# A change to a kernel

A Trainium2 kernel in Tile. Each change is traced through the code before it is run; then its result is given, and at the end why.

## The inputs

From the reference program:

~~~python
D_MODEL = 2048
BATCH = 1
SEQ = 256
DEPTH = 2
HEAD_DIM = 128
D_MIX = D_MODEL
N_HEADS_A = 10
N_HEADS_B = 6
N_HEADS_C = 8
N_HEADS_D = 8
IDX_HEADS = 16
IDX_DIM = 64
TOPK_MAX = 256
DILATED = ((128, 1), (512, 4), (2048, 16))
BLOCK = 128
ROPE_THETA = 10000.0
EPS = 1e-6
A_Q = N_HEADS_A * HEAD_DIM
IDX_Q = IDX_HEADS * IDX_DIM
B_W = N_HEADS_B * HEAD_DIM
C_W = N_HEADS_C * HEAD_DIM
D_W = N_HEADS_D * HEAD_DIM
SPLIT0 = (A_Q, HEAD_DIM, HEAD_DIM, IDX_Q, IDX_DIM, IDX_HEADS, B_W, B_W, B_W, D_MIX)
SPLIT1 = (C_W, C_W, C_W, D_W, D_W, D_W, N_HEADS_D, D_MIX)
IN0 = sum(SPLIT0)
IN1 = sum(SPLIT1)
F32 = jnp.float32
DEPTH_2 = 1
GDN_HEADS = 8
GDN_HEAD_DIM = 128
GDN_WIDTH = GDN_HEADS * GDN_HEAD_DIM
GDN_CONV = 4
GDN_CHUNK = 64
RWKV_HEAD_DIM = 64
RWKV_HEADS = 16
RWKV_WIDTH = RWKV_HEADS * RWKV_HEAD_DIM
RWKV_DECAY_LORA = 96
RWKV_ICLR_LORA = 96
RWKV_SHIFT_COLS = 3 * RWKV_WIDTH + RWKV_DECAY_LORA + RWKV_ICLR_LORA
RWKV_LN_EPS = 64e-5
S5_GROUP = 16
S5_WIDTH = 1024
def setup_inputs(seed=0):
    out = dict(first_inputs(seed))
    for name, value in second_inputs(seed + 1).items():
        if name != "x":
            out[name + "_2"] = value
    return out
def setup_inputs(seed=0):
    import zlib
    import numpy as np
    out = dict(_drawn_inputs(seed))
    spreads = {}
    factors = {}
    for name, (base, spread) in spreads.items():
        noise = np.random.default_rng([zlib.crc32(name.encode()), seed]).standard_normal(out[name].shape)
        drawn = base * np.exp(spread * noise) if base else spread * noise
        out[name] = __import__('jax').numpy.asarray(drawn.astype(out[name].dtype))
    for name, factor in factors.items():
        out[name] = (out[name] * factor).astype(out[name].dtype)
    return out
~~~

## The kernel

This version passes the check below. Parts that the changes do not touch are left out, as marked.

~~~python
from contextlib import ExitStack
import numpy as np
import concourse.bass as bass
import concourse.tile as tile
from concourse import mybir
from concourse.masks import make_identity
F32 = mybir.dt.float32
F32R = mybir.dt.float32r
AF = mybir.ActivationFunctionType
ALU = mybir.AluOpType
AX = mybir.AxisListType
PSUM = bass.MemoryType.PSUM
DRAM = bass.MemoryType.DRAM
D = 2048
S = 256
KT = 16
EPS = 1e-6
NEG = -1.0e30
MARK = -3.0e38
LAT = dict(small=12.0, turn=2.5, bc=8.5, fd=10.0, fb=1.2, fh=0.8, z=0.3, sm=8.85, pt=1.42, st=6.0, ix=0.55, top=9.0, s5=11.0, inv=34.0, pr=1.3,
           prz=1.6, feat=15.0, prod=2.2, c1=1.25, c3=1.3, gn=11.0, sc=6.5, conv=22.5, ln=4.1, rw=2.3, rb=9.0, gp=1.0,
           kt=1.0, gu=3.25, gc=1.3, gR=1.5, go=1.0, gg=7.2)
class Flow:
    def __init__(self, K, gen, ring):
        self.K, self.gen, self.ring, self.turn = K, gen, ring, 0
        self.ready, self.done, self.count = K.clock, False, 0
    def step(self):
        K = self.K
        keep = K.ring, K.turn
        K.ring, K.turn = self.ring, self.turn
# ... lines 31 to 40 left out
        K.ring, K.turn = keep
class Parts(tuple):
    def __new__(cls, both):
        self = super().__new__(cls, (both[:, :, 0], both[:, :, 1]))
        self.both = both
        return self
class Ker:
# ... lines 48 to 50 left out
        self.after = self.hook = lambda: None
        self.ahead, self.order = lambda kc: None, []
        self.pc = self.pool("const", 1)
# ... lines 54 to 59 left out
        self.pd = self.pool("dr", 1, space=DRAM)
        self.consts()
    def pool(self, name, bufs, es=None, **k):
        return (es or self.es).enter_context(self.tc.tile_pool(name=name, bufs=bufs, **k))
    def t(self, pool, shape, tag, dt=F32, **k):
        self.n += 1
        return pool.tile(list(shape), dt, tag=tag, name=f"{tag}_{self.n}", **k)
    def ps(self):
        i = self.ring[self.turn % len(self.ring)]
        self.turn += 1
        return self.t(self.pm[i], [128, 512], f"ps{i}")
    def drain(self, f, count=1 << 30):
        while not f.done and f.count < count:
            f.step()
    def dbg(self, name, ap):
        if name in self.a:
            self.nc.sync.dma_start(self.a[name], ap)
    def cload(self, name, shape=None, src=None):
        t = self.t(self.pc, shape or self.a[name].shape, name)
        self.nc.scalar.dma_start(t, src if src is not None else self.a[name])
        return t
    def consts(self):
        nc = self.nc
        self.ident = self.t(self.pc, [128, 128], "ident")
        make_identity(nc, self.ident)
        self.ones = self.t(self.pc, [128, 128], "ones")
        nc.gpsimd.memset(self.ones, 1.0)
        self.mhalf = self.t(self.pc, [128, 64], "mhalf")
        nc.gpsimd.memset(self.mhalf, -0.5)
        with self.tc.high_priority(offset=40000):
            warm = self.t(self.pc, [128, 1], "warm")
            self.act(warm, self.mhalf[:, 0:1], AF.Tanh)
            self.dummies(self.ident, 8)
    def dummies(self, m, n):
        p = self.t(self.pm[1], [128, 512], "ps1")
        for _ in range(n):
            self.nc.tensor.matmul(p[:, 0:128], self.ident, m, start=True, stop=True)
    def tt(self, out, a, b, op, eng=None):
        return (eng or self.nc.vector).tensor_tensor(out=out, in0=a, in1=b, op=op)
    def stt(self, out, a, s, b, op0, op1, **k):
        return self.nc.vector.scalar_tensor_tensor(out=out, in0=a, scalar=s, in1=b, op0=op0, op1=op1, **k)
    def ts(self, out, a, s1, s2, op0, op1=None, eng=None, **k):
        e = eng or self.nc.vector
        if op1 is None:
            return e.tensor_scalar(out=out, in0=a, scalar1=s1, scalar2=None, op0=op0, **k)
        return e.tensor_scalar(out=out, in0=a, scalar1=s1, scalar2=s2, op0=op0, op1=op1, **k)
    def act(self, out, a, f, **k):
        return self.nc.scalar.activation(out=out, in_=a, func=f, **k)
    def mm(self, out, l, r, st=True, sp=True, **k):
        n = int(np.prod(r.shape[1:])) / 2.4
        self.clock += n if r.dtype == F32R else 4 * n * l.shape[0] / 128
        i = self.nc.tensor.matmul(out, l, r, start=st, stop=sp, **k)
        self.last = i.ins
        return i
    def tr(self, out, a):
        self.clock += 4 * a.shape[0] / 2.4
        return self.nc.tensor.transpose(out, a, self.ident)
    def flow(self, gen, ring):
        f = Flow(self, gen, ring)
        self.flows.append(f)
        return f
    def tick(self):
        for f in list(self.flows):
            while not f.done and f.ready <= self.clock:
                f.step()
    def rsqrt(self, out, a, n):
        self.nc.gpsimd.tensor_tensor(out=out, in0=a, in1=self.mhalf[:, 0:n], op=ALU.pow)
    def split(self, h, l, src, scale=None):
        if scale is None:
            i = self.nc.scalar.copy(h, src)
            j = self.tt(l, src, h.bitcast(F32), ALU.subtract)
        else:
            i = self.act(h, src, AF.Copy, scale=scale)
            j = self.stt(l, src, scale, h.bitcast(F32), ALU.mult, ALU.subtract)
        return [i.ins, j.ins]
    def linked(self):
        es = ExitStack()
        for i in self.order:
            es.enter_context(self.tc.issue_after(i))
        return es
    KC = 2
    HP, HPE = 5000, 4600
    def weights(self, w, blocks, nk=KT, pool=None, KC=KC):
        runs, off = [], 0
        for c0, n in [r for b in blocks for r in (b if isinstance(b, list) else [b])]:
            if runs and runs[-1][0] + runs[-1][1] == c0:
                runs[-1][1] += n
            else:
                runs.append([c0, n, off])
            off += n
        for kc in range(0, nk, KC):
          self.ahead(kc)
          with self.tc.high_priority(offset=self.HP), self.linked():
            raw = self.t(self.pw, [128, KC, off], "raw", bufs=6)
            for c0, n, o in runs:
                d = self.nc.sync.dma_start(
                    raw[:, :, o:o + n],
                    w[kc * 128:(kc + KC) * 128, c0:c0 + n].rearrange("(k p) c -> p k c", p=128))
            h, l = (self.t(pool or self.pw, [128, KC, off], tag, F32R, bufs=8 if pool else 3) for tag in ("wh", "wl"))
            i = self.split(h, l, raw)
            self.lastw = i[1]
          if self.order:
              self.order = [d.ins] + i
          yield kc, h, l
    def projW(self, w, blocks, x, evac, nk=KT, need=None):
        xh, xl = x
        pt = self.t(self.pp, [128, 4, S], "pj")
        for kc, h, l in self.weights(w, blocks, nk):
            for k in range(self.KC):
                kk = kc + k
                o = 0
                for b, blk in enumerate(blocks):
                    n = sum(r[1] for r in blk) if isinstance(blk, list) else blk[1]
                    wh, wl = h[:, k, o:o + n], l[:, k, o:o + n]
                    st = kk == 0 and b % 2 == 0
                    sp = kk == nk - 1
                    kw = dict(skip_group_check=True)
                    self.mm(pt[0:n, b], wh, xh[:, kk], st, False, **kw)
                    self.mm(pt[0:n, b], wh, xl[:, kk], False, False, **kw)
                    self.mm(pt[0:n, b], wl, xh[:, kk], False, sp, **kw)
                    o += n
                    self.tick()
        if self.must is not None:
            self.drain(self.must)
        if need is not None:
            need()
        with self.tc.high_priority(offset=self.HPE):
            evac(pt)
        self.after()
    def projW2(self, w, blocks, x, evac, dst, need=None):
        for o in range(0, len(blocks), 2):
            pt = self.t(self.pp, [128, 2, 2, S], "pj")
            for kc, h, l in self.weights(w, blocks[o:o + 2], KC=4):
                for k in range(4):
                    kk = kc + k
                    for b in range(2):
                        bs = slice(b * 128, b * 128 + 128)
                        self.mm(pt[:, b].rearrange("p a s -> p (a s)"), h[:, k, bs],
                                x.both[:, kk].rearrange("p a s -> p (a s)"), kk == 0, False)
                        self.mm(pt[:, b, 0], l[:, k, bs], x[0][:, kk], False, kk == KT - 1)
                        self.tick()
            if o == 0:
                e = dst()
            with self.tc.high_priority(offset=self.HPE):
                self.nc.scalar.copy(e[:, o:o + 2], pt[:, :, 1])
                self.tt(e[:, o:o + 2], pt[:, :, 0], e[:, o:o + 2], ALU.add)
        if self.must is not None:
            self.drain(self.must)
        if need is not None:
            need()
        with self.tc.high_priority(offset=self.HPE):
            evac(e)
        self.after()
    def projT(self, w, c0, n, x, evac, nk=KT):
        xh, xl = x
        pt = self.t(self.pp, [128, 2, 512], "pj")
        for kc, h, l in self.weights(w, [(c0, n)], nk):
            for k in range(self.KC):
                kk = kc + k
                for t in range(2):
                    ts = slice(t * 128, t * 128 + 128)
                    st, sp = kk == 0, kk == nk - 1
                    self.mm(pt[:, t, 0:n], xh[:, kk, ts], h[:, k, 0:n], st, False)
                    self.mm(pt[:, t, 0:n], xh[:, kk, ts], l[:, k, 0:n], False, False)
                    self.mm(pt[:, t, 0:n], xl[:, kk, ts], h[:, k, 0:n], False, sp)
                    self.tick()
        if self.must is not None:
            self.drain(self.must)
        with self.tc.high_priority(offset=self.HPE):
            evac(pt)
        self.after()
    def projT2(self, w, c0, n, x, evac, pool):
        xh, xl = x
        parts = list(self.weights(w, [(c0, n)], pool=pool))
        for t in range(2):
            ts = slice(t * 128, t * 128 + 128)
            pt = self.t(self.pp, [128, 2, 512], "pj")[:, 0]
            for kc, h, l in parts:
                for k in range(self.KC):
                    kk = kc + k
                    st, sp = kk == 0, kk == KT - 1
                    self.mm(pt[:, 0:n], xh[:, kk, ts], h[:, k, 0:n], st, False)
                    self.mm(pt[:, 0:n], xh[:, kk, ts], l[:, k, 0:n], False, False)
                    self.mm(pt[:, 0:n], xl[:, kk, ts], h[:, k, 0:n], False, sp)
            evac(t, pt)
    def squares(self, xg, g, ss):
        for t in range(2):
            junk = self.t(self.pwk, [128, 512], "junk", bufs=2)
            self.act(junk, xg[:, t], AF.Square, accum_out=ss[:, t, g:g + 1])
    def feed(self, xg, g, x, nw, ss=None):
        if ss is not None:
            self.squares(xg, g, ss)
        for k2 in range(0, 4, 2):
            pt = self.ps().rearrange("p (k s) -> p k s", k=2)
            for k in range(2):
                for t in range(2):
                    self.tr(pt[:, k, t * 128:t * 128 + 128], xg[:, t, (k2 + k) * 128:(k2 + k) * 128 + 128])
            for k in range(2):
                kk = 4 * g + k2 + k
                i = self.split(x[0][:, kk], x[1][:, kk], pt[:, k], nw if isinstance(nw, float) else nw[:, kk:kk + 1])
        return i
    def rstd(self, ss, name, n=D, r=None):
        s1 = self.t(self.pc, [128, 2], name + "s")
        self.nc.vector.tensor_reduce(out=s1, in_=ss, axis=AX.X, op=ALU.add)
        self.ts(s1, s1, 1.0 / n, EPS, ALU.mult, ALU.add)
        r = self.t(self.pc, [128, 2], name) if r is None else r
        self.rsqrt(r, s1, 2)
        return r
    def bcast(self, r, name, o=None):
        o = self.t(self.pc, [128, S], name) if o is None else o
        def steps():
            dgs = []
            for t in range(2):
                dgs.append(self.t(self.pc, [128, 128], "dg", bufs=2))
                self.ts(dgs[t], self.ident, r[:, t:t + 1], None, ALU.mult)
            yield LAT["bc"]
            p = self.ps()
            for t in range(2):
                self.mm(p[:, t * 128:t * 128 + 128], self.ones, dgs[t])
            self.nc.scalar.copy(o, p[:, 0:S])
        self.must = self.flow(steps(), (0, 0, 0, 1))
        return o
    def xtiles(self, tag, pool=None):
        return Parts(self.t(pool or self.px, [128, KT, 2, S], tag, F32R))
    def rope(self, out, pt, nb, hd, C, T, rows=128):
        half = hd // 2
        A = self.t(self.pwk, [128, 4, S], "ropeA", bufs=2)
        B = self.t(self.pwk, [128, 4, S], "ropeB", bufs=2)
        bc = lambda ap, n: ap.unsqueeze(1).to_broadcast([n, nb, S])
        self.tt(A[0:rows, 0:nb], pt[0:rows, 0:nb], bc(C[0:rows], rows), ALU.mult)
        for p in range(0, rows, hd):
            lo, hi = slice(p, p + half), slice(p + half, p + hd)
            self.tt(B[lo, 0:nb], pt[hi, 0:nb], bc(T[hi], half), ALU.mult)
            self.tt(B[hi, 0:nb], pt[lo, 0:nb], bc(T[lo], half), ALU.mult)
        self.tt(out, A[0:rows, 0:nb], B[0:rows, 0:nb], ALU.add)
    def softmax_pair(self, q, ks, vs, bias, scale):
        nc = self.nc
        PT = [None, None]
# ... lines 298 to 301 left out
        for t in range(2):
            nk = 128 * (t + 1)
            z = self.ps()
            for j in range(2):
                self.mm(z[:, j * nk:(j + 1) * nk], q[:, j, t * 128:t * 128 + 128], ks[j][:, 0:nk])
            zb = self.t(self.pwk, [128, 2, 256], "zb", bufs=3)
            c = 2 * t
            for j in range(2):
                nc.vector.tensor_tensor_reduce(
                    out=zb[:, j, 0:nk], in0=z[:, j * nk:(j + 1) * nk], in1=bias(t, j), op0=ALU.add, op1=ALU.max,
                    scale=1.0, scalar=NEG * 4, accum_out=mx[:, c + j:c + j + 1])
            self.ts(mx[:, c:c + 2], mx[:, c:c + 2], -scale, None, ALU.mult)
            for j in range(2):
                self.act(zb[:, j, 0:nk], zb[:, j, 0:nk], AF.Exp, scale=scale, bias=mx[:, c + j:c + j + 1],
                         accum_out=sm[:, c + j:c + j + 1])
            nc.vector.reciprocal(ri[:, c:c + 2], sm[:, c:c + 2])
            for j in range(2):
                self.ts(zb[:, j, 0:nk], zb[:, j, 0:nk], ri[:, c + j:c + j + 1], None, ALU.mult)
# ... lines 320 to 323 left out
    def pv(self, q, p, vs, last):
        l1 = last
        PT = []
# ... lines 327 to 346 left out
        yield
    def gate_proj(self, w, c0, x, y, rbc, yo, need):
        def evac(g):
            def f(pt):
                gt = pt
                th = self.t(self.pwk, [128, 4, S], "ropeB", bufs=self.gb)
                self.tt(gt, pt, rbc.unsqueeze(1).to_broadcast([128, 4, S]), ALU.mult)
                self.act(th, gt, AF.Tanh, scale=0.5)
                self.stt(gt, th, 1.0, gt, ALU.add, ALU.mult)
                sl = slice(4 * g, 4 * g + 4)
                self.tt(gt, gt, y[:, sl], ALU.mult)
                self.split(yo[0][:, sl], yo[1][:, sl], gt, 0.5)
            return f
# ... lines 360 to 362 left out
    def out_proj(self, w, yo, xsrc, xdst, x, nw, ss):
        nc = self.nc
        for g in range(4):
            def evac(pt, g=g):
                xg = self.t(self.pwk, [128, 2, 512], "xg", bufs=2)
                sl = slice(g * 512, g * 512 + 512)
                nc.sync.dma_start(xg, xsrc[:, sl].rearrange("(t p) c -> p t c", p=128))
                self.tt(xg, pt, xg, ALU.add)
                nc.sync.dma_start(xdst[:, sl].rearrange("(t p) c -> p t c", p=128), xg)
                self.feed(xg, g, x, nw, ss)
            self.projT(w, g * 512, 512, yo, evac)
# ... lines 374 to 377 left out
        K.pwk, K.gb = K.pool("evenw", 2, es), 2
# ... lines 379 to 394 left out
        def ev_iq(pt, g):
            if g == 0:
                K.tt(rp, rp, rbc.unsqueeze(1).to_broadcast([128, 4, S]), ALU.mult)
            K.rope(iq[:, 4 * g:4 * g + 4], pt, 4, 64, C2, T2)
        def ev_small(pt):
            K.rope(ka.unsqueeze(1), pt[:, 0:1], 1, 128, C1, T1)
            K.tt(vaT, pt[:, 1], rbc, ALU.mult)
            K.rope(ik[0:64].unsqueeze(1), pt[:, 2:3], 1, 64, C2, T2, rows=64)
            nc.vector.tensor_copy(ik[64:128], ik[0:64])
            K.tt(iwz[0:16], pt[64:80, 2], rbc[64:80], ALU.mult)
        def turn_small():
            yield LAT["small"]
            p = K.ps()
            for t in range(2):
                K.mm(p[:, t * 16:t * 16 + 16], iwz[:, t * 128:t * 128 + 128], K.ident[:, 0:16])
                K.tr(p[:, 256 + t * 128:384 + t * 128], vaT[:, t * 128:t * 128 + 128])
            nc.vector.tensor_copy(iw, p[:, 0:32].rearrange("p (t c) -> p t c", t=2))
            nc.scalar.copy(va, p[:, 256:512].rearrange("p (t c) -> p t c", t=2))
# ... lines 413 to 466 left out
        for dst, o, c0 in ((y, 10, 2640), (kb, 0, 3408)):
# ... lines 468 to 471 left out
            def ev_v(pt, g=g):
                for t in range(2):
                    K.act(vb[:, t, g * 384:g * 384 + 384], pt[:, t, 0:384], AF.Copy, scale=r[:, t:t + 1])
            K.projT(w, 4176 + g * 384, 384, x, ev_v)
        have += [kb, vb]
        K.yt = yo()
        K.gate_proj(w, 4944, x, y, rbc, K.yt, lambda g: K.drain(fl, 2 * g + 2))
        K.drain(fl)
def odd_layer(K, x, rbc, r, yo):
    nc, a = K.nc, K.a
    with ExitStack() as es:
        pl = K.pool("odd", 1, es)
        K.pwk, K.gb = K.pool("oddw", 2, es), 1
# ... lines 485 to 494 left out
        scale = 128 ** -0.5
        def qk(c0, dst):
            for g in range(2):
                K.projW2(w, [(c0 + (4 * g + b) * 128, 128) for b in range(4)], x,
                         lambda pt: K.tt(pt, pt, rbc.unsqueeze(1).to_broadcast([128, 4, S]), ALU.mult),
                         lambda: dst[:, 4 * g:4 * g + 4])
# ... lines 501 to 505 left out
            def ev_c(pt, g=g):
                for t in range(2):
                    K.act(vc[:, t, g * 512:g * 512 + 512], pt[:, t], AF.Copy, scale=r[:, t:t + 1])
# ... lines 509 to 542 left out
            def ev_d(pt, g=g):
                for t in range(2):
                    K.act(vd[:, t, g * 344:g * 344 + 344], pt[:, t, 0:344], AF.Copy, scale=r[:, t:t + 1])
# ... lines 546 to 586 left out
        K.yt = yo()
        K.gate_proj(w, 6152, x, y, rbc, K.yt, lambda g: K.drain(fl, 2 * g - 2))
        K.drain(fl)
def first_block(K):
# ... lines 591 to 596 left out
    py = K.pool("y0", 1, ey)
    def spare(p):
        t = K.t(p, [128, 8192], "y")
        return t[:, 0:4096], t[:, 4096:8192]
    T = {}
    xall, scr = spare(py)
    xgs = [xall[:, 1024 * g:1024 * g + 1024].rearrange("p (t c) -> p t c", t=2) for g in range(4)]
    with K.tc.high_priority(offset=20000):
# ... lines 605 to 628 left out
    K.ahead = ahead
    def hooks():
        ha, hb = spare(py)
        T.update(s5_params(K, ha, hb))
        yield
    rot0 = hooks()
    K.hook = lambda: next(rot0, None)
# ... lines 636 to 640 left out
        K.pwk = K.pool("out0", 2, es)
# ... lines 642 to 649 left out
    K.after = lambda: [next(rot) for _ in range(next(many, 0))]
    odd_layer(K, xt1, rb1, r1, lambda: K.xtiles("y", py1))
    K.close_y = ey.close
    return x1, K.yt, T, prm
MAGIC = 12582912.0
TWO_PI = (6.28125, 0.0019340515136718750, 1.2516975402832031e-06, 4.1206960786332465e-10)
def s5_params(K, ha, hb):
    nc, a = K.nc, K.a
    T = {"b": K.t(K.pd, [8, 128, 4, 256], "s5b"), "c": K.t(K.pd, [8, 128, 256], "s5c"),
# ... lines 659 to 673 left out
    B = hb[0:64, 2048:4096]
# ... lines 675 to 702 left out
    K.act(tn, x, AF.Tanh, scale=0.5)
# ... lines 704 to 715 left out
    K.act(ck, r8, AF.Sin, scale=0.5)
# ... lines 717 to 762 left out
    X = hb[:, 0:2048].rearrange("p (k r j c) -> p k r j c", k=8, r=2, j=2)
# ... lines 764 to 772 left out
        st = st2[(k // 2 + 3) % 5]
# ... lines 774 to 776 left out
def s5_rotations(K, T, ha, hb):
# ... lines 778 to 781 left out
    for k in range(8):
# ... lines 783 to 785 left out
        for b in (0, 2):
            PQ = K.t(K.pw, [128, 2, 512], "raw", bufs=6).rearrange("p a (b r m) -> p a b r m", b=2, r=2)
            P, Q = PQ[:, 0], PQ[:, 1]
# ... lines 789 to 800 left out
    def __getitem__(self, i):
        if isinstance(i, tuple):
            v = list.__getitem__(self, i[1])
            return v[(i[0],) + i[2:]] if len(i) > 2 else v[i[0]]
        return list.__getitem__(self, i)
class Block2:
    def __init__(self, K, x, r, rbc, es):
        self.K, self.x, self.r, self.rbc = K, x, r, rbc
        self.nc, self.a = K.nc, K.a
        self.w = K.a["w_in_2"][0]
        self.po = K.pool("outs", 1, es)
        self.pe = K.pool("evac", 4, es)
        self.o = [None] * 3
        self.nq, self.sums = 0, False
        self.rb4 = rbc.unsqueeze(1).to_broadcast([128, 4, S])
    def out(self, i):
        self.o[i] = self.K.t(self.po, [128, 8, S], f"o{i}")
    def groups(self, c0, n):
        return [[(c0 + (4 * g + b) * 128, 128) for b in range(4)] for g in range(n // 4)]
    def s5_u(self):
        K = self.K
# ... lines 822 to 825 left out
            def evac(pt, g=g):
                sl = slice(4 * g, 4 * g + 4)
                K.tt(pt, pt, self.rb4, ALU.mult)
                h, l = (K.t(self.pe, [128, 4, S], "ev", F32R) for _ in range(2))
                K.split(h, l, u[:, sl])
                for y, t in enumerate((h, l)):
                    for i in range(4):
                        self.nc.sync.dma_start(self.ud[sl, i, y].rearrange("k r s -> r k s"),
                                               t.bitcast(F32)[32 * i:32 * i + 32])
            K.projW2(self.w, blocks, self.x, evac, lambda: u[:, 4 * g:4 * g + 4])
    def s5(self, pl, T, prm):
        K, nc = self.K, self.nc
        u = self.o[2]
        n = lambda tag="s5w", dt=F32: K.t(pl, [128, 2, S], tag, dt, bufs={"s5w": 2, "s5x": 4}.get(tag, 1))
        def operands(k, i):
            rb, b = n("s5r"), n("bt", F32R)
            nc.sync.dma_start(rb, T["b"][k, :, i:i + 2])
            nc.scalar.copy(b, rb)
            ru, u = n("s5r"), n("us", F32R)
            for x in (0, 64):
                nc.sync.dma_start(ru[x:x + 64], self.ud[k, i:i + 2].rearrange("i y r s -> (y r) i s"))
            nc.scalar.copy(u, ru)
            return b, u
        for k in range(8):
            ct = K.t(pl, [128, 2, 128], "ct")
            nc.sync.dma_start(ct, T["c"][k].rearrange("p (a c) -> p a c", a=2))
            X = []
# ... lines 853 to 855 left out
            for i in range(4):
# ... lines 857 to 865 left out
                A, B = n(), n()
# ... lines 867 to 874 left out
                Q = B
                A, B = n("s5x"), A
# ... lines 877 to 905 left out
    def s5_glu(self, prm):
        K = self.K
        y = self.o[2]
        for g in range(2):
            def evac(pt, g=g):
                th = K.t(self.pe, [128, 4, S], "ev")
                for b in range(4):
                    K.act(th[:, b], pt[:, b], AF.Tanh, scale=0.5, bias=prm["glubh"][:, 4 * g + b:4 * g + b + 1])
                sl = slice(4 * g, 4 * g + 4)
                K.stt(y[:, sl], th, 1.0, y[:, sl], ALU.add, ALU.mult)
            K.projW(self.a["s5_glu_w_2"][0], [((4 * g + b) * 128, 128) for b in range(4)], self.g2, evac, nk=8)
    def rwkv_feats(self, pl, prm, C):
        K, nc, a = self.K, self.nc, self.a
        f = K.t(K.pd, [24, 128, S], "rf")
        wl, al = K.t(pl, [96, S], "wl"), K.t(pl, [96, S], "al")
        baz = K.t(pl, [128, S], "baz")
        nc.gpsimd.memset(baz, 0.0)
        def staged():
            fp = K.t(self.pe, [128, 4, S + 1], "ev")
            nc.gpsimd.memset(fp[:, :, 0:1], 0.0)
            return fp
        def ev_l(pt):
            fp = staged()
            K.tt(fp[0:96, 0:2, 1:S + 1], pt[0:96, 0:2], self.rbc[0:96].unsqueeze(1).to_broadcast([96, 2, S]), ALU.mult)
            K.tt(baz[0:16], pt[96:112, 0], self.rbc[96:112], ALU.mult)
            tm = K.t(self.pe, [128, 4, S], "ev")
            for b, dst in ((0, wl), (1, al)):
                K.act(tm[0:96, b], fp[0:96, b, 1:S + 1], AF.Copy, scale=prm["omul"][0:96, b:b + 1])
                K.stt(dst, fp[0:96, b, 0:S], prm["mul"][0:96, b:b + 1], tm[0:96, b], ALU.mult, ALU.add)
            K.act(wl, wl, AF.Tanh)
        K.projW(self.w, [[(7184, 96), (4096, 16)], [(7280, 96)]], self.x, ev_l)
        def evac(fp, blks, norms=None):
            K.tt(fp[:, :, 1:S + 1], fp[:, :, 1:S + 1], self.rb4, ALU.mult)
            tm = K.t(self.pe, [128, 4, S], "ev")
            for b, c in enumerate(blks):
                K.act(tm[:, b], fp[:, b, 1:S + 1], AF.Copy, scale=prm["omu"][:, c:c + 1])
                K.stt(tm[:, b], fp[:, b, 0:S], prm["mu"][:, c:c + 1], tm[:, b], ALU.mult, ALU.add)
            if norms is not None:
                for b, c in enumerate(blks):
                    K.act(fp[:, b, 0:S], tm[:, b], AF.Square, scale=prm["kk"][:, c - 8:c - 7])
                    K.mm(norms[32 * b:32 * b + 32, 0:S], C["hsel"], fp[:, b, 0:S])
            for b in (0, 2):
                nc.sync.dma_start(f[blks[b]:blks[b] + 2].rearrange("b p s -> p b s"), tm[:, b:b + 2])
        def proj(blks, norms=None):
            fp = []
            def dst():
                fp.append(staged())
                return fp[0][:, :, 1:S + 1]
            K.projW2(self.w, [(4112 + 128 * c, 128) for c in blks], self.x, lambda pt: evac(fp[0], blks, norms), dst)
        rn = K.t(pl, [128, 2, S], "rn")
        p = K.ps().rearrange("p (g s) -> p g s", g=2)
        for g in range(2):
            proj(tuple(range(8 + 4 * g, 12 + 4 * g)), p[:, g])
        K.act(rn, p, AF.Ln, bias=C["eps"])
        K.act(rn, rn, AF.Exp, scale=-0.5)
        return f, wl, al, baz, rn, lambda q: proj((2 * q, 2 * q + 1, 16 + 2 * q, 17 + 2 * q))
    def images(self, pl):
        K, nc = self.K, self.nc
        z = K.t(pl, [128, 2048], "G8")[:, 0:520]
        nc.gpsimd.memset(z, 0.0)
        self.uim, self.dim_ = [], []
        for i in range(2):
            self.uim.append(K.t(K.pd, [16 * 4160], f"uim{i}"))
            self.dim_.append(K.t(K.pd, [16 * 4160], f"dim{i}"))
            nc.scalar.dma_start(self.dim_[i].rearrange("(p c) -> p c", p=128), z)
    def inverse64(self, pl, usrc, C, turn, n=8):
        K, nc = self.K, self.nc
# ... lines 973 to 979 left out
        LB = K.t(pl, [np_, 272], "LB")
# ... lines 981 to 987 left out
        for m in (2, 4, 8):
# ... lines 989 to 991 left out
            T = b4[0:np_, 272:272 + n_ * m * m].rearrange("q (p i j) -> q p i j", p=n_, i=m)
# ... lines 993 to 1022 left out
        def prod(l, r):
            p = K.ps()
            pv = p.rearrange("p (n s) -> p n s", s=64)
            for i in range(n):
                for d in range(2):
                    rows = slice(64 * d, 64 * d + 64)
                    K.mm(pv[rows, i], l[rows, i], r[rows, i])
            return pv
# ... lines 1031 to 1037 left out
        AT = K.t(pl, [128, n, 64], "AT")
# ... lines 1039 to 1041 left out
    def rwkv(self, pl, q, f, wl, al, rn, prm, C):
        K, nc = self.K, self.nc
# ... lines 1044 to 1053 left out
        bonw = K.t(pl, [128, 2, 128], "bonw")
# ... lines 1055 to 1057 left out
        cv = lambda ap: ap.rearrange("p i (c t) -> p i c t", c=4)
        def lora(u, src, bias):
            p = K.ps()
            o = d4[:, u]
            for i in range(2):
                K.mm(p[:, i * S:i * S + S], up[:, u, i * 128:i * 128 + 128], src)
                K.act(o[:, i], p[:, i * S:i * S + S], AF.Tanh, scale=0.5, bias=col(bias, i))
            return o
# ... lines 1066 to 1073 left out
        c0 = float(-0.5 * np.exp(-0.5))
# ... lines 1075 to 1082 left out
        K.act(E2, cum, AF.Exp, scale=-1.0)
        K.ts(aa, aa, 0.5, 0.5, ALU.mult, ALU.add)
        e4 = w4("e4")
        kk, k2 = e4[:, 0], e4[:, 1]
# ... lines 1087 to 1090 left out
        KR, BK = G8[:, 0], G8[:, 1]
# ... lines 1092 to 1110 left out
        W = K.t(self.po, [128, 4, 4, 128], "o0")
        E = K.t(pl, [128, 4, 4, 128], "E8")
        U = K.t(pl, [128, 8, 64], "h2")
        ST = K.t(pl, [128, 4, 4, 64], "a4")
        PC = K.t(pl, [64, 4, 4], "PC")
# ... lines 1116 to 1146 left out
        AT = yield from self.inverse64(pl, lambda d, rows: U[rows], C, q)
        G8 = K.t(pl, [128, 2048], "G8")
        part = lambda o, w=256: G8[:, o:o + w].rearrange("p (h s) -> p h s", s=64)
        Y = G8[:, 0:512].rearrange("p (c h s) -> p c h s", c=2, h=4)
# ... lines 1151 to 1201 left out
    def gdn_qkv(self, dst, which):
        K = self.K
        for g, blocks in enumerate(self.groups(0, 24)):
            if g not in which:
                continue
            def evac(pt, g=g):
                K.tt(pt, pt, self.rb4, ALU.mult)
                self.nc.sync.dma_start(dst[4 * g:4 * g + 4].rearrange("b p s -> p b s"), pt)
            K.projW2(self.w, blocks, self.x, evac, lambda: K.t(self.pe, [128, 4, S], "ev"))
            self.nq = g + 1
    def gdn_scalars(self, pl, baz, C):
        K, nc, a = self.K, self.nc, self.a
# ... lines 1214 to 1225 left out
        K.act(y, y, AF.Exp, scale=-1.0)
        K.act(y, y, AF.Ln, bias=K.ones[:, 0:1])
# ... lines 1228 to 1248 left out
    def gdn(self, pl, hf, src, sc, prm, C):
        K, nc = self.K, self.nc
# ... lines 1251 to 1253 left out
        KQ = K.t(pl, [128, 4, 2, 2, 128], "E8")
# ... lines 1255 to 1289 left out
        RW = K.t(pl, [128, 2, 2, 4], "RW")
# ... lines 1291 to 1307 left out
        RB = K.t(pl, [128, 2, 4, S], "G8")
        nc.sync.dma_start(RB.rearrange("p k h s -> p (k h s)"),
                          drw.rearrange("r s -> (r s)").partition_broadcast(128))
        for kind in range(2):
            rv = RB[:, kind].rearrange("p h (c t) -> p (h c) t", c=2)
            K.tt(rv, rv, C["gm"][:, kind * 128:kind * 128 + 128].unsqueeze(1).to_broadcast([128, 8, 128]), ALU.add)
        for h in range(4):
            for c in range(2):
                e = RB[:, :, h, c * 128:c * 128 + 128]
                K.act(e, e, AF.Exp, bias=cb[:, c, h:h + 1])
        yield LAT["rb"]
        for h in range(4):
# ... lines 1320 to 1325 left out
        UA = RB
        uu = UA[:, 0].rearrange("p h (c t) -> p (h c) t", c=2)
        AT = yield from self.inverse64(pl, lambda d, rows: uu[rows, :, 64 * d:64 * d + 64], C, hf)
# ... lines 1329 to 1331 left out
        for c in range(2):
            p = K.ps()
            for h in range(4):
                K.tr(pv4(p)[:, h], vf[:, h, c * 128:c * 128 + 128])
            K.tt(Vt[:, c], pv4(p), b4(bn[:, c, hs]), ALU.mult)
            yield 0.5
        Kt = K.t(pl, [128, 4, 128], "f2")
        p = K.ps()
        for h in range(4):
            K.tr(pv4(p)[:, h], KQ[:, h, 0, 0])
        K.tt(Kt, pv4(p), b4(kd), ALU.mult)
        yield LAT["kt"]
# ... lines 1344 to 1349 left out
        for c in range(2):
            R = Vt[:, c]
# ... lines 1352 to 1360 left out
            for h in range(4):
                K.mm(pv4(p)[lo, h], AT[lo, 2 * h + c], R[lo, h])
            nc.scalar.copy(vn[lo], pv4(p)[lo])
            yield LAT["gc"]
            p = K.ps()
            for h in range(4):
                K.mm(pv4(p)[hi, h], uu[lo, 2 * h + c, 64:128], vn[lo, h])
            K.tt(R[hi], pv4(p)[hi], R[hi], ALU.add)
            yield LAT["gR"]
            p = K.ps()
            for h in range(4):
                K.mm(pv4(p)[hi, h], AT[hi, 2 * h + c], R[hi, h])
            nc.scalar.copy(vn[hi], pv4(p)[hi])
            yield LAT["gc"]
            if c == 0:
                p = K.ps()
                for h in range(4):
                    K.mm(pv4(p)[:, h], Kt[:, h], vn[:, h])
                nc.scalar.copy(Sm, pv4(p))
            po = K.ps()
            for h in range(4):
                K.mm(pv4(po)[:, h], UA[:, 1, h, c * 128:c * 128 + 128], vn[:, h])
            if c == 0:
                nc.scalar.copy(og, pv4(po))
            else:
                p = K.ps()
                for h in range(4):
                    K.mm(pv4(p)[:, h], KQ[:, h, 1, 1], Sm[:, h])
                K.tt(og, pv4(p), b4(eR[:, 1]), ALU.mult)
                K.tt(og, pv4(po), og, ALU.add)
            yield LAT["go"]
            osq = c4[:, 1]
            ss, rs = K.t(pl, [128, 4], "gss"), K.t(pl, [128, 4], "grs")
            for h in range(4):
                K.act(osq[:, h], og[:, h], AF.Square, accum_out=ss[:, h:h + 1])
            K.ts(ss, ss, 1.0 / 128, EPS, ALU.mult, ALU.add)
            K.rsqrt(rs, ss, 4)
            K.tt(og, og, b4(rs), ALU.mult)
            yield LAT["gg"]
            p = K.ps()
            for h in range(4):
                K.tr(pv4(p)[:, h], og[:, h])
            K.act(self.o[0][:, hs, c * 128:c * 128 + 128], pv4(p), AF.Copy, scale=prm["gnw"])
    def gates(self, groups, dst):
        K, nc = self.K, self.nc
        bias = self.a["gate_b_2"][0].rearrange("n c -> (n c)")
        for gi in groups:
            def evac(pt, gi=gi):
                e = K.t(self.pe, [128, 2, 512], "ev")
                gb = K.t(self.pe, [128, 2, 512], "ev")[:, 0]
                nc.sync.dma_start(gb, bias[gi * 512:gi * 512 + 512].partition_broadcast(128))
                for t in range(2):
                    K.stt(e[:, t], pt[:, t], self.r[:, t:t + 1], gb, ALU.mult, ALU.add)
                K.act(e, e, AF.Tanh, scale=0.5)
                nc.sync.dma_start(dst[gi], e)
            K.projT(self.w, 10448 + gi * 512, 512, self.x, evac)
    def z_gate(self, pl, i, c0, factor, need=None):
        K = self.K
        oh, ol = (K.t(pl, [128, 8, S], tag, F32R) for tag in ("E8", "G8"))
        for g, blocks in enumerate(self.groups(c0, 8)):
            def evac(pt, g=g):
                sl = slice(4 * g, 4 * g + 4)
                z = pt
                th = K.t(self.pe, [128, 4, S], "ev")
                K.tt(z, pt, self.rb4, ALU.mult)
                K.act(th, z, AF.Tanh, scale=0.5)
                K.stt(z, th, 1.0, z, ALU.add, ALU.mult)
                K.tt(z, z, self.o[i][:, sl], ALU.mult)
                K.split(oh[:, sl], ol[:, sl], z, factor)
            K.projW2(self.w, blocks, self.x, evac, lambda: K.t(self.pe, [128, 4, S], "ev"),
                     need=need and (lambda g=g: need(g)))
        return oh, ol
    def branch(self, n, o2, gd, acc, m=None):
        K, nc = self.K, self.nc
        for g in range(4):
            def evac(pt, g=g):
                th = K.t(self.pe, [128, 2, 512], "ev")
                nc.sync.dma_start(th, gd[4 * n + g])
                K.stt(th, th, 1.0, pt, ALU.add, ALU.mult)
                if self.sums:
                    sm = K.t(self.pe, [128, 2, 512], "ev")
                    nc.sync.dma_start(sm, acc[g])
                    K.tt(th, th, sm, ALU.add)
                if m is None:
                    nc.sync.dma_start(acc[g], th)
                else:
                    K.feed(th, g, m, 0.5)
            K.projT(self.a["w_branch_2"][0, n], g * 512, 512, o2, evac, nk=8)
        self.sums = True
def load_params(K, rows, name, pool, dma, t=None, order=None):
    nc = K.nc
    t = K.t(pool, [128, 128], "prow") if t is None else t
    o = 0
    where = {}
    for key, ap, n in rows:
        d = dma(t[o:o + n], ap)
        if order is not None:
            order.append(d.ins)
        where[key] = (o, n)
        o += n
    p = K.ps()
    nc.tensor.transpose(p[:, 0:o], t[0:o], K.ident[0:o, 0:o])
    c = K.t(K.pc, [128, o], name + "c")
    nc.vector.tensor_copy(c, p[:, 0:o])
    return {key: c[:, w:w + n] for key, (w, n) in where.items()}
def params(K):
    with ExitStack() as es:
        return params_(K, K.pool("prows", 3, es))
def params_(K, pool):
    a, nc = K.a, K.nc
    rw = lambda ap: ap.rearrange("(b p) -> b p", p=128)
    prm = load_params(K, [("norm1", rw(a["norm1"]), 16),
                          ("norm2", rw(a["norm_w_2"][0]), 16), ("mu", rw(a["rwkv_mu_2"][0, 0:3072]), 24),
                          ("w0h", rw(a["rwkv_w0_2"][0]), 8), ("a0h", rw(a["rwkv_a0_2"][0]), 8),
                          ("kk", rw(a["rwkv_k_k_2"][0]), 8), ("ka", rw(a["rwkv_k_a_2"][0]), 8)], "pa", pool, nc.gpsimd.dma_start)
    prm.update(load_params(K, [("lnxw", rw(a["rwkv_lnx_w_2"][0]), 8), ("lnxb", rw(a["rwkv_lnx_b_2"][0]), 8),
                               ("rk", rw(a["rwkv_r_k_2"][0].rearrange("h n -> (h n)")), 8),
# ... lines 1478 to 1480 left out
    for h in ("w0h", "a0h", "glubh"):
        K.ts(prm[h], prm[h], 0.5, None, ALU.mult)
    prm["omu"] = K.t(K.pc, [128, 24], "omu")
    K.ts(prm["omu"], prm["mu"], -1.0, 1.0, ALU.mult, ALU.add)
    prm["oka"] = K.t(K.pc, [128, 8], "oka")
    K.ts(prm["oka"], prm["ka"], -1.0, 1.0, ALU.mult, ALU.add)
    prm["mul"], prm["omul"] = K.t(K.pc, [96, 2], "mul"), K.t(K.pc, [96, 2], "omul")
    nc.scalar.dma_start(prm["mul"], a["rwkv_mu_2"][0, 3072:3264].rearrange("(b p) -> p b", p=96))
    K.ts(prm["omul"], prm["mul"], -1.0, 1.0, ALU.mult, ALU.add)
    return prm
def block2_consts(K, pl, prm):
    nc, a = K.nc, K.a
    pk = K.t(pl, [128, a["c_pack"].shape[1]], "cpack")
    nc.sync.dma_start(pk, a["c_pack"])
    C = {}
    o = 0
    for name, n in PACK:
        C[name] = pk[:, o:o + n]
        o += n
    return C
PACK = [("ms", 64), ("mi", 64), ("off", 64), ("hsel", 32), ("blk1", 128), ("hot", 64), ("gm", 256),
        ("tri", 128), ("rsel", 256), ("rmask", 256), ("eps", 1), ("eps4", 1)]
def second_block(K, x1, yt, w_out1, T, prm):
    nc, a = K.nc, K.a
    es = K.es
    xt = K.xtiles("x")
    x2u = K.t(K.pd, [S, D], "x2u")
    ssA, ssB = K.t(K.pc, [128, 2, 4], "ssA"), K.t(K.pc, [128, 2, 4], "ssB")
    with ExitStack() as e2:
        K.pwk = K.pool("out1", 2, e2)
        for g in range(4):
            def evac(pt, g=g):
                sl = slice(g * 512, g * 512 + 512)
                xg = K.t(K.pwk, [128, 2, 512], "xg", bufs=2)
                xw = K.t(K.pwk, [128, 2, 512], "xw", bufs=2)
                gf = K.t(K.pwk, [128, 512], "gf", bufs=2)
                nc.sync.dma_start(gf, a["norm_f"][sl].partition_broadcast(128))
                nc.sync.dma_start(xg, x1[:, sl].rearrange("(t p) c -> p t c", p=128))
                if pt is not None:
                    K.tt(xg, pt, xg, ALU.add)
                K.tt(xw, xg, gf.unsqueeze(1).to_broadcast([128, 2, 512]), ALU.mult)
                nc.sync.dma_start(x2u[:, sl].rearrange("(t p) c -> p t c", p=128), xw)
                for t in range(2):
                    junk = K.t(K.pwk, [128, 512], "junk", bufs=2)
                    K.act(junk, xg[:, t], AF.Square, accum_out=ssA[:, t, g:g + 1])
                K.feed(xw, g, xt, prm["norm2"], ssB)
            if yt is None:
                evac(None)
            else:
                K.projT(w_out1, g * 512, 512, yt, evac)
        rf = K.rstd(ssA, "rf")
        s1 = K.t(K.pc, [128, 2], "s1b")
        nc.vector.tensor_reduce(out=s1, in_=ssB, axis=AX.X, op=ALU.add)
        K.tt(s1, s1, rf, ALU.mult)
        K.tt(s1, s1, rf, ALU.mult)
        K.ts(s1, s1, 1.0 / D, EPS, ALU.mult, ALU.add)
        r2 = K.t(K.pc, [128, 2], "r2")
        K.rsqrt(r2, s1, 2)
        K.tt(r2, r2, rf, ALU.mult)
        rbc = K.bcast(r2, "rb")
    K.close_y()
    with ExitStack() as e2:
        gd = K.t(K.pd, [12, 128, 2, 512], "gates")
        with ExitStack() as e3:
            B = Block2(K, xt, r2, rbc, e3)
            pcn = K.pool("b2c", 1, e3)
            C = block2_consts(K, pcn, prm)
            pr = K.pool("rec", 1, e3)
            B.images(pr)
            e4 = ExitStack()
            ps5 = K.pool("s5", 1, e4)
            f, wl, al, baz, rn, feats = B.rwkv_feats(pcn, prm, C)
            B.out(1)
            gq = K.t(K.pd, [24, 128, S], "gqkv")
            feats(0)
            nf, nr = [1], [0]
            def chains():
                for q in range(4):
                    while nf[0] <= q:
                        yield 1.0
                    yield from B.rwkv(pr, q, f, wl, al, rn, prm, C)
                    nr[0] += 1
                B.out(0)
                sc = yield from B.gdn_scalars(pcn, baz, C)
                while B.nq < 6:
                    yield 1.0
                for hf in range(2):
                    yield from B.gdn(pr, hf, gq, sc, prm, C)
                    yield
            main = K.flow(chains(), (0,))
            B.s5_u()
            side = K.flow(B.s5(ps5, T, prm), (1,))
            for q in range(1, 4):
                feats(q)
                nf[0] = q + 1
            for g in range(6):
                B.gdn_qkv(gq, (g,))
            B.gates((0, 1, 2, 4, 5, 6, 8, 9, 10), gd)
            K.drain(side)
            B.s5_glu(prm)
            for i, n in enumerate(("d_o0", "d_o1", "d_o2")):
                if n in a:
                    nc.sync.dma_start(a[n].rearrange("b p s -> p b s"), B.o[i])
            e4.close()
            pz = K.pool("zs", 1, e3)
            acc = K.t(K.pd, [4, 128, 2, 512], "acc")
            o2 = B.z_gate(pz, 2, 9424, 0.125)
            B.gates((11,), gd)
            B.branch(2, o2, gd, acc)
            while nr[0] < 4:
                main.step()
            o2 = B.z_gate(pz, 1, 7376, 0.5)
# ... lines 1593 to 1600 left out
        fin = K.t(pz, [128, 2, D], "fin")
        ssC = K.t(K.pc, [128, 2, 4], "ssC")
        out = a["out"].rearrange("b s d -> (b s) d")
        def operands(g):
            sl = slice(g * 512, g * 512 + 512)
            xg = K.t(pz, [128, 2, 512], "xg", bufs=2)
            gf = K.t(pz, [128, 512], "gf", bufs=2)
            nc.sync.dma_start(gf, a["final_norm_w_2"][sl].partition_broadcast(128))
            nc.sync.dma_start(xg, x2u[:, sl].rearrange("(t p) c -> p t c", p=128))
            return sl, xg, gf
        def rows(t, pt, g, sl, xg):
            K.stt(xg[:, t], xg[:, t], rf[:, t:t + 1], pt, ALU.mult, ALU.add)
            junk = K.t(pz, [128, 512], "junk", bufs=2)
            K.act(junk, xg[:, t], AF.Square, accum_out=ssC[:, t, g:g + 1])
        for g in range(3):
            def evac(pt, g=g):
                sl, xg, gf = operands(g)
                for t in range(2):
                    rows(t, pt[:, t], g, sl, xg)
                K.tt(fin[:, :, sl], xg, gf.unsqueeze(1).to_broadcast([128, 2, 512]), ALU.mult)
            K.projT(a["w_out_2"][0], g * 512, 512, m, evac)
        sl, xg, gf = operands(3)
        def last(t, pt):
            rows(t, pt, 3, sl, xg)
            s1, r3 = K.t(K.pc, [128, 1], f"r3s{t}"), K.t(K.pc, [128, 1], f"r3{t}")
            nc.vector.tensor_reduce(out=s1, in_=ssC[:, t], axis=AX.X, op=ALU.add)
            K.ts(s1, s1, 1.0 / D, EPS, ALU.mult, ALU.add)
            K.rsqrt(r3, s1, 1)
            K.tt(fin[:, t, sl], xg[:, t], gf, ALU.mult)
            for h in range(2):
                hs = slice(h * 1024, h * 1024 + 1024)
                K.ts(fin[:, t, hs][:, 0:512], fin[:, t, hs][:, 0:512], r3, None, ALU.mult)
                K.act(fin[:, t, hs][:, 512:1024], fin[:, t, hs][:, 512:1024], AF.Copy, scale=r3)
                nc.sync.dma_start(out[t * 128:t * 128 + 128, hs], fin[:, t, hs])
        K.projT2(a["w_out_2"][0], 1536, 512, m, last, K.pool("hold", 1, e2))
def body(tc, a):
    with ExitStack() as es:
        K = Ker(tc, a, es)
        x1, yt, T, prm = first_block(K)
        second_block(K, x1, yt, a["w_out1"], T, prm)
def const_arrays():
# ... lines 1642 to 1645 left out
    for hd in (128, 64):
        half = hd // 2
        inv = f(10000.0) ** (-np.arange(half, dtype=f) / f(half))
        ang = (pos[:, None] * inv[None, :].astype(f)).astype(f).astype(np.float64)
        co, si = np.cos(ang).T, np.sin(ang).T
        n = 128 // half
        rp.append(np.concatenate([co] * n, 0))
        rp.append(np.concatenate([si, -si] * (n // 2), 0))
    c["c_rope"] = np.stack(rp).astype(f)
# ... lines 1655 to 1686 left out
_INS = ["x", "norm0", "w_in0", "w_out0", "norm1", "w_in1", "b_f1", "w_out1", "norm_f", "norm_w_2", "w_in_2",
# ... lines 1688 to 1691 left out
def kernel(**inputs):
# ... lines 1693 to 1698 left out
    for n, v in given.items():
        arrays[f"in_{n}_dram"] = v
        a[n] = nc.dram_tensor(f"in_{n}_dram", v.shape, mybir.dt.from_np(v.dtype), kind="ExternalInput").ap()
    a["out"] = nc.dram_tensor("out_0_dram", (1, S, D), F32, kind="ExternalOutput").ap()
# ... lines 1703 to 1707 left out
~~~

## The check

Each version is built for the chip and then run in the instruction-level simulator with its race detector on. The run must end, and the outputs must be finite and agree with the reference within bounds. A version can fail by a data race, a semaphore race, a deadlock, NaN or inf, wrong values, a read of memory that it has not written, or a refusal by the build. The simulator fills memory that was never written with NaN and refuses most reads of bytes that still belong to an earlier tile. Tile gives a tile its slot at its first write; tiles of one tag take their slots in the order in which the code first writes them, while other ready work may be reordered; a deadlock over slots is found when the kernel is built.

## Change 1, to the kernel above

~~~diff
--- before.py
+++ after.py
@@ -210,15 +210,18 @@
         with self.tc.high_priority(offset=self.HPE):
             evac(e)
         self.after()
-    def projT(self, w, c0, n, x, evac, nk=KT):
+    def projT(self, w, c0, n, x, evac, nk=KT, bias=None):
         xh, xl = x
         pt = self.t(self.pp, [128, 2, 512], "pj")
+        if bias is not None:
+            for t in range(2):
+                self.mm(pt[:, t, 0:n], bias[0][t], bias[1], True, False)
         for kc, h, l in self.weights(w, [(c0, n)], nk):
             for k in range(self.KC):
                 kk = kc + k
                 for t in range(2):
                     ts = slice(t * 128, t * 128 + 128)
-                    st, sp = kk == 0, kk == nk - 1
+                    st, sp = kk == 0 and bias is None, kk == nk - 1
                     self.mm(pt[:, t, 0:n], xh[:, kk, ts], h[:, k, 0:n], st, False)
                     self.mm(pt[:, t, 0:n], xh[:, kk, ts], l[:, k, 0:n], False, False)
                     self.mm(pt[:, t, 0:n], xl[:, kk, ts], h[:, k, 0:n], False, sp)
@@ -1401,19 +1404,40 @@
             for h in range(4):
                 K.tr(pv4(p)[:, h], og[:, h])
             K.act(self.o[0][:, hs, c * 128:c * 128 + 128], pv4(p), AF.Copy, scale=prm["gnw"])
+    def gate_bias(self):
+        K, nc = self.K, self.nc
+        self.gbr = K.t(K.pd, [12, 3, 512], "gbr")
+        b = K.t(self.pe, [128, 2, 512], "ev")[0:12, 0]
+        nc.sync.dma_start(b, self.a["gate_b_2"][0].rearrange("n (q c) -> (n q) c", c=512))
+        bp = K.t(self.pe, [128, 2, 512], "ev", F32R)[0:12]
+        K.split(bp[:, 0], bp[:, 1], b)
+        for i, part in enumerate((0, 0, 1)):
+            nc.sync.dma_start(self.gbr[:, i], bp[:, part].bitcast(F32))
+        inv, h, c = K.t(K.pc, [128, 2], "rinv"), K.t(K.pc, [128, 2, 2], "rinvp", F32R), K.t(K.pc, [128, 2, 3], "rinvc")
+        nc.vector.reciprocal(inv, self.r)
+        K.split(h[:, 0], h[:, 1], inv)
+        for i, part in enumerate((0, 1, 0)):
+            nc.vector.tensor_copy(c[:, :, i], h[:, part].bitcast(F32))
+        p = K.ps()
+        self.rdiv = []
+        for t in range(2):
+            K.tr(p[0:3, 128 * t:128 * t + 128], c[:, t])
+            self.rdiv.append(K.t(K.pc, [128, 128], "dg", F32R, bufs=2)[0:3])
+            nc.scalar.copy(self.rdiv[t], p[0:3, 128 * t:128 * t + 128])
+        self.rhalf = K.t(K.pc, [128, 2], "rhalf")
+        K.ts(self.rhalf, self.r, 0.5, None, ALU.mult)
     def gates(self, groups, dst):
         K, nc = self.K, self.nc
-        bias = self.a["gate_b_2"][0].rearrange("n c -> (n c)")
         for gi in groups:
+            with K.tc.high_priority(offset=K.HP):
+                gb = K.t(self.pe, [128, 2, 512], "ev")[0:3, 0]
+                nc.sync.dma_start(gb, self.gbr[gi])
             def evac(pt, gi=gi):
                 e = K.t(self.pe, [128, 2, 512], "ev")
-                gb = K.t(self.pe, [128, 2, 512], "ev")[:, 0]
-                nc.sync.dma_start(gb, bias[gi * 512:gi * 512 + 512].partition_broadcast(128))
                 for t in range(2):
-                    K.stt(e[:, t], pt[:, t], self.r[:, t:t + 1], gb, ALU.mult, ALU.add)
-                K.act(e, e, AF.Tanh, scale=0.5)
+                    K.act(e[:, t], pt[:, t], AF.Tanh, scale=self.rhalf[:, t:t + 1])
                 nc.sync.dma_start(dst[gi], e)
-            K.projT(self.w, 10448 + gi * 512, 512, self.x, evac)
+            K.projT(self.w, 10448 + gi * 512, 512, self.x, evac, bias=(self.rdiv, gb.bitcast(F32R)))
     def z_gate(self, pl, i, c0, factor, need=None):
         K = self.K
         oh, ol = (K.t(pl, [128, 8, S], tag, F32R) for tag in ("E8", "G8"))
@@ -1549,6 +1573,7 @@
             B.images(pr)
             e4 = ExitStack()
             ps5 = K.pool("s5", 1, e4)
+            B.gate_bias()
             f, wl, al, baz, rn, feats = B.rwkv_feats(pcn, prm, C)
             B.out(1)
             gq = K.t(K.pd, [24, 128, S], "gqkv")
~~~

### Trace

1. Hunks in order.
   - `projT` gains `bias`: two matmuls per call into `pt[:, t, 0:n]` (tag "pj") with start True, and the kk == 0 start is dropped when a bias is given.
   - `gate_bias` is new: DRAM tile "gbr" [12, 3, 512], two "ev" tiles from `self.pe` (bufs 4), "rinv", "rinvp", "rinvc" and "rhalf" in `K.pc`, one `K.ps()` tile, and two tiles of tag "dg" in `K.pc` (bufs 2, F32R).
   - `gates` loads `gb` [3, 512] from `self.gbr[gi]` into an "ev" tile, uses it as the moving operand, and evacuates by Tanh with scale `rhalf`.
   - `second_block` calls `B.gate_bias()` after pool "s5" is opened and before `B.rwkv_feats`.

2. Arithmetic of the bias. The `gbr` rows are parts (0, 0, 1) of b: bh, bh, bl. The columns of `c` are parts (0, 1, 0) of 1/r: ih, il, ih. A K=3 matmul gives ih·bh + il·bh + ih·bl, which is b/r to the split's precision. `K.act(e[:, t], pt[:, t], AF.Tanh, scale=self.rhalf[:, t:t + 1])` gives tanh(0.5·r·(xw + b/r)) = tanh(0.5·(r·xw + b)). The old pair `K.stt` and Tanh with scale 0.5 gave the same. The values agree.

3. Accumulation flags. For t=0 and t=1, `pt[:, t]` is 512 fp32 = 2 KiB, one bank each. Each bias matmul has start True in its own bank. At kk=0 `st` is False, so the product adds onto the bits just set; at kk=15 `sp` is True. The Trainium skill states that a start clears the bits of the whole bank, and here nothing else lives in that bank. Calls without a bias still get `st` at kk == 0. This closes.

4. Shapes in `gate_bias`. `gate_b_2[0]` viewed "(n q) c" with c=512 yields 12 rows if it is [3, 2048], matching the old indexing by `gi * 512` for gi 0..11. `bp[:, 0]` and `bp[:, 1]` are [12, 512], both written by `K.split` before the DMAs read them. `c[:, t]` is [128, 3], all three columns written by the `tensor_copy` loop. `K.tr` puts it at `p[0:3, ...]`, and `nc.scalar.copy` moves it to `rdiv[t]`, partitions 0 to 2. The matmul operands `rdiv[t]` and `gb` both start at partition 0 with three rows. `gb` is loaded by DMA and viewed as F32R; its bits come from split F32R values. Whether the build wants a rounding producer for that view is not shown by any printed line, so no finding rests on it.

5. `gb` lifetimes. One "ev" tile per group is held from its load until the two bias matmuls, and `e` takes a second. There are four slots, and `gb` is read before `evac` needs its tile. No cycle comes from this.

6. The tag "dg". Who else uses it? `bcast` has `dgs.append(self.t(self.pc, [128, 128], "dg", bufs=2))` for t in 0, 1. Same pool, same tag, two slots of 512 bytes per partition. The question is which pair is written first in the second block.

7. `second_block` runs `rbc = K.bcast(r2, "rb")` well above `B.gate_bias()`. At first sight its two "dg" tiles come first and are released by the matmul `self.mm(p[:, ...], self.ones, dgs[t])`, after which `rdiv` would take the slots.

8. Correction to step 7: `bcast` does not run those lines. `steps` is a generator, and the call ends in `self.must = self.flow(steps(), (0, 0, 0, 1))`. `flow` only builds a `Flow` and appends it; `Flow.__init__` sets `ready`, `done` and `count` and does not step. The body starts only at `self.tick()` or `self.drain(self.must)`, both inside the projections. (The body of `step` is partly left out; that the generator advances only there follows from the calls printed.)

9. What lies between `bcast` and `gate_bias`: `K.close_y()` (`ey.close`), `Block2(...)`, the pools, `block2_consts` (one DMA), `B.images` (a memset and DMAs). None ticks. Inside `gate_bias`, `K.split`, `K.tr`, `K.ts` and `K.ps` do not tick either. So the code order of first writes for "dg" in this block is: `rdiv[0]`, `rdiv[1]`, then `dgs[0]`, `dgs[1]` at the first `tick` in the first `projW` of `rwkv_feats`, where `f.ready <= self.clock`.

10. Slots by hand. The first block's "dg" tiles have been read by their matmuls and are free. `rdiv[0]` takes one slot and `rdiv[1]` the other. `dgs[0]` must wait for a release. The readers of `rdiv[t]` are the bias matmuls of every gate group: gi 0, 1, 2, 4, 5, 6, 8, 9, 10 from `B.gates((0, 1, ...), gd)`, then gi 11 after `z_gate`, and further calls may lie in the left-out lines 1593 to 1600. The slot is free only after the last of these, gi 11 at the earliest.

11. Can those matmuls run without `dgs`? `dgs` feeds `p`, then `self.nc.scalar.copy(o, p[:, 0:S])` writes `rbc`. The first projection's `ev_l` reads `self.rbc[0:96]` to empty its "pj" tile, and later evacuations multiply by `self.rb4`. A "pj" tile spans at least 2 banks ([128, 2, 512] fp32 is 4 KiB), and PSUM has 8 banks, so at most four are alive. Tiles of one tag get slots in code order. Ahead of the gates stand `ev_l`, the `feats` groups, `s5_u` and six `gdn_qkv` groups at two "pj" tiles each through `projW2`: far more than four. Their release needs an evacuation that, for the first of them, needs `rbc`.

12. The cycle: `dgs[0]` waits for `rdiv[0]`; `rdiv[0]` waits for the gate bias matmuls; these wait for a "pj" slot; the slots wait for `ev_l`; `ev_l` waits for `rbc`; `rbc` waits for `dgs`. Reordering of ready work does not break it, since no member is ready. `high_priority` changes order, not slots.

13. Remaining places. `K.tc.high_priority(offset=K.HP)` around `gb` cannot precede the `gbr` writes, since Tile tracks those accesses. `rhalf` is written once before any gate. `inv` reads `self.r`, written by `K.rsqrt` and `K.tt` before. Nothing else fails.

14. Weighing: the slot cycle holds on every schedule and is met while the kernel is built, when slots are assigned. The F32R view of DMA-loaded data in step 4 is only an open possibility of refusal. The forecast is a deadlock over the two "dg" slots, found at the build.

Verdict before the run: it deadlocks (chance of passing: 4 in 100).

### Result

The version deadlocked.

~~~text
DeadlockException: Deadlock detected!
Tile s5tb_1794_11023 (needed by I-11024, InstDMACopy from kernel.py::867) is waiting for a slot of tag 's5tb' of pool 's5' (bufs=2); all of that tag's slots are held by s5tb_1749_10727, s5tb_1772_10853.
Tile ct_1848_11356 (needed by I-11357, InstDMACopy from kernel.py::854) is waiting for a slot of tag 'ct' of pool 's5' (bufs=1); all of that tag's slots are held by ct_1734_10645.
Tile o0_1939_11829 (needed by I-11834, InstMemset from kernel.py::1119) is waiting for a slot of tag 'o0' of pool 'outs' (bufs=1); all of that tag's slots are held by o0_1688_10344.
Tile f2_1900_11622 (needed by I-11623, InstMemset from kernel.py::1083) is waiting for a slot of tag 'f2' of pool 'rec' (bufs=1); all of that tag's slots are held by f2_1661_10165.
Tile a4_1942_11832 (needed by I-11835, InstMemset from kernel.py::1120) is waiting for a slot of tag 'a4' of pool 'rec' (bufs=1); all of that tag's slots are held by a4_1691_10347.
Tile dg_1527_9301 (needed by I-9302, InstTensorScalarPtr from kernel.py::104) is waiting for a slot of tag 'dg' of pool 'const' (bufs=2); all of that tag's slots are held by dg_1516_9277, dg_1517_9280.
Tile bonw_1884_11533 (needed by I-11645, InstTensorScalarPtr from kernel.py::104) is waiting for a slot of tag 'bonw' of pool 'rec' (bufs=1); all of that tag's slots are held by bonw_1650_10097.
Tile pj_1569_9563 (needed by I-9570, InstMatmult from kernel.py::111) is waiting for a slot of tag 'pj' of pool 'pproj' (bufs=2); all of that tag's slots are held by pj_1523_9289, pj_1555_9470.
Tile wh_1580_9632 (needed by I-9634, InstTensorCopy from kernel.py::129) is waiting for a slot of tag 'wh' of pool 'wst' (bufs=3); all of that tag's slots are held by wh_1571_9566, wh_1574_9588, wh_1577_9610.
[cut]
~~~

## Trying a fix

Steps 8 to 12 found this. `dg_1527_9301`, the first `dgs` tile, waits on both "dg" slots, held by `dg_1516_9277` and `dg_1517_9280`, the `rdiv` pair. The call must follow `rwkv_feats`, whose `projW` drains `bcast`; separate tags would need 1 KiB more per partition.

~~~diff
--- before.py
+++ after.py
@@ -1574,6 +1574,6 @@
             e4 = ExitStack()
             ps5 = K.pool("s5", 1, e4)
+            f, wl, al, baz, rn, feats = B.rwkv_feats(pcn, prm, C)
             B.gate_bias()
-            f, wl, al, baz, rn, feats = B.rwkv_feats(pcn, prm, C)
             B.out(1)
             gq = K.t(K.pd, [24, 128, S], "gqkv")
~~~

The first `projW` drains `self.must` before `ev_l`, so both `dgs` tiles are written and read before `rdiv` claims their slots. No printed later line asks for "dg", and no space is added. The main risk is a refusal that the deadlock hid: `gb` comes from a DMA and is only viewed as F32R, whereas `s5` copies its loaded operands into F32R tiles. That keeps the forecast moderate. Chance of passing: 60 in 100.

The patched version passed the check.

The run confirms that drawing the `rdiv` tiles after `rwkv_feats` breaks the cycle, and that the check accepts the F32R view of `gb`, the risk the forecast named; the patched version was not run on a chip. The patch cures the fault for the check and keeps the whole change, giving up only the early place of `gate_bias`. Tags of their own for `rdiv` would mend it too, untested for space.

## Why change 1 failed

The rule that decides the case is stated with the check: a tile takes its slot at its first write, and tiles of one tag are first written in the code's order. For a deferred generator that order runs from where it is stepped, not from where it is called. Before the change, tag "dg" had no printed user but `bcast`, whose tiles die at its matmuls.

On a chip. The build stops while the instructions are being ordered, so no program exists and nothing reaches a chip.

The trace in hindsight. Steps 8 to 10 decided it: the deferred generator, the order of first writes and the two slots. Step 7's "its two "dg" tiles come first" is false; `rdiv[0]` and `rdiv[1]` come first, as steps 8 and 9 correct. The message gives two slots for "pj", within step 11's bound of four. Steps 11 and 12 leave a link out: `ev_l` empties only the first "pj" tile, while `projW2` copies its own into an "ev" tile without reading `rbc`. The second slot is therefore held only indirectly, probably because that "ev" tile comes after `tm` of `ev_l` in the order of first writes; the printed part of the message does not show this link. Step 8 leaned on the partly left-out `step`; the message's holders bear it out. The open doubt of step 4, the F32R view of DMA-loaded rows, is settled for the check by the patched version, which keeps those lines.

To carry over. When a change adds long-lived tiles under a tag that a deferred generator also uses, find where the generator's steps first write that tag, and check whether the new tiles take the slots before that and are held by any use that needs its result.
